# A change to a kernel

A Trainium2 kernel in Tile. Each change is traced through the code before it is run; then its result is given, and at the end why.

## The inputs

From the reference program:

~~~python
D_MODEL = 1024
BATCH = 1
SEQ = 512
DEPTH = 2
DEC_BATCH = 8
DEC_SEQ = 8
PAST_LEN = 4096
PAGE_SIZE = 128
N_MIXERS = 2
N_A = (DEPTH + 1) // 2
N_B = DEPTH // 2
A_WIDTH = 2 * D_MODEL
A_CONV = 3
B_WIDTH = 2 * D_MODEL
B_CONV = 4
B_HEADS = 4
B_DK = B_WIDTH // B_HEADS
B_DV = B_WIDTH // B_HEADS
B_CHUNK = 64
RMS_EPS = 1e-6
LN_EPS = 1e-5
kernel_name = "hybrid_shortconv_mlstm_step"
_drawn_inputs = setup_inputs
def setup_inputs(seed: int = 0) -> dict:
    key = jax.random.key(seed)
    ks = jax.random.split(key, 24)
    f32 = jnp.float32
    def nrm(k, shape, scale):
        return jax.random.normal(k, shape, f32) * scale
    ig_bias = nrm(ks[19], (N_B, B_HEADS), 0.1)
    fg_bias = jnp.linspace(3.0, 6.0, B_HEADS, dtype=f32)[None, :] + nrm(ks[20], (N_B, B_HEADS), 0.01)
    return {
        'x_prompt': nrm(ks[0], (BATCH, SEQ, D_MODEL), 1.0),
        'x_sample': nrm(ks[1], (DEC_BATCH, DEC_SEQ, D_MODEL), 1.0),
        'state_conv_a': nrm(ks[2], (N_A, DEC_BATCH, A_CONV - 1, A_WIDTH), 1.0),
        'state_conv_b': nrm(ks[3], (N_B, DEC_BATCH, B_CONV - 1, B_WIDTH), 1.0),
        'state_C': nrm(ks[4], (N_B, DEC_BATCH, B_HEADS, B_DK, B_DV), B_DK ** -0.5),
        'state_n': nrm(ks[5], (N_B, DEC_BATCH, B_HEADS, B_DK), B_DK ** -0.5),
        'state_m': nrm(ks[6], (N_B, DEC_BATCH, B_HEADS), 1.0),
        'norm_w': 1.0 + nrm(ks[7], (DEPTH, D_MODEL), 0.02),
        'final_norm_w': 1.0 + nrm(ks[8], (D_MODEL,), 0.02),
        'a_w_in': nrm(ks[9], (N_A, D_MODEL, 4 * A_WIDTH), D_MODEL ** -0.5),
        'a_conv_w': nrm(ks[10], (N_A, A_CONV, A_WIDTH), A_CONV ** -0.5),
        'a_w_out': nrm(ks[11], (N_A, A_WIDTH, D_MODEL), A_WIDTH ** -0.5),
        'b_w_in': nrm(ks[12], (N_B, D_MODEL, 2 * B_WIDTH), D_MODEL ** -0.5),
        'b_conv_w': nrm(ks[13], (N_B, B_CONV, B_WIDTH), B_CONV ** -0.5),
        'b_conv_b': nrm(ks[14], (N_B, B_WIDTH), 0.02),
        'b_w_q': nrm(ks[15], (N_B, B_WIDTH, B_HEADS * B_DK), B_WIDTH ** -0.5),
        'b_w_k': nrm(ks[16], (N_B, B_WIDTH, B_HEADS * B_DK), B_WIDTH ** -0.5),
        'b_w_v': nrm(ks[17], (N_B, B_WIDTH, B_HEADS * B_DV), B_WIDTH ** -0.5),
        'b_w_if': nrm(ks[18], (N_B, 3 * B_WIDTH, 2 * B_HEADS), (3 * B_WIDTH) ** -0.5),
        'b_b_if': jnp.concatenate([ig_bias, fg_bias], axis=-1),
        'b_skip': 1.0 + nrm(ks[21], (N_B, B_WIDTH), 0.02),
        'b_onorm_w': 1.0 + nrm(ks[22], (N_B, B_WIDTH), 0.02),
        'b_w_out': nrm(ks[23], (N_B, B_WIDTH, D_MODEL), B_WIDTH ** -0.5),
    }
def setup_inputs(seed=0):
    import zlib
    import numpy as np
    out = dict(_drawn_inputs(seed))
    spreads = {}
    factors = {}
    for name, (base, spread) in spreads.items():
        noise = np.random.default_rng([zlib.crc32(name.encode()), seed]).standard_normal(out[name].shape)
        drawn = base * np.exp(spread * noise) if base else spread * noise
        out[name] = __import__('jax').numpy.asarray(drawn.astype(out[name].dtype))
    for name, factor in factors.items():
        out[name] = (out[name] * factor).astype(out[name].dtype)
    return out
~~~

## The kernel

This version passes the check below. Parts that the changes do not touch are left out, as marked.

~~~python
from collections import deque
from contextlib import ExitStack, nullcontext
import numpy as np
import concourse.bass as bass
from concourse import mybir
F32 = mybir.dt.float32
F32R = mybir.dt.float32r
BF16 = mybir.dt.bfloat16
AF = mybir.ActivationFunctionType
ALU = mybir.AluOpType
PSUM = bass.MemoryType.PSUM
DRAM = bass.MemoryType.DRAM
P = 128
D = 1024
W = 2048
KD = D // P
NW = W // P
NH = 4
NP = 512
NS = 64
NT = NP + NS
# ... lines 22 to 29 left out
    COLS[_name] = _n
    _n += _cnt
NCOL = _n
CST = {}
_n = 0
for _name, _cnt in (("ident", 128), ("ones", 128), ("causal", 128), ("smask", 256), ("sel", 64),
                    ("seln", 4), ("gmask", 4), ("k_low", 1), ("v_low", 1), ("v_one", 2)):
# ... lines 37 to 43 stand in the diff
H0 = 4
H1 = 2
WARM2 = 14
LAG = 6
AHEAD = 2
FH = 2
SECOND = tuple(range(3, 14, 2))
# ... lines 51 to 56 left out
def trunk(tc, io):
    nc = tc.nc
    ctx = ExitStack()
    with ctx:
        act = ctx.enter_context(tc.tile_pool(name="act", bufs=N_SLOT))
        wpool = ctx.enter_context(tc.tile_pool(name="wpool", bufs=2))
        const = ctx.enter_context(tc.tile_pool(name="const", bufs=1))
        small = ctx.enter_context(tc.tile_pool(name="small", bufs=2))
        accs = [None, None]
        bank_tag = ["b1"]
        def accumulators(name, blocks=None):
            for i in (1,) if blocks is None else (1, 0):
                if accs[i] is not None:
                    accs[i][0].close()
                    accs[i] = None
            for i in (0, 1) if blocks else (1,):
                stack = ctx.enter_context(ExitStack())
                accs[i] = stack, stack.enter_context(tc.tile_pool(name=f"{name}{i}", bufs=4, space=PSUM))
        loads = {}
        def load_buffers(tag, name, bufs=None):
            for t in ("C", "raw") if tag == "raw" else ("C",):
                if t in loads:
                    loads.pop(t)[0].close()
            stack = ctx.enter_context(ExitStack())
            loads[tag] = stack, stack.enter_context(tc.tile_pool(name=name, bufs=1)), bufs
        def load_tile(name, tag):
            uid[0] += 1
            return loads[tag][1].tile([P, 2, 512], F32, name=f"{name}{uid[0]}", tag=tag, bufs=loads[tag][2])
        dram = ctx.enter_context(tc.tile_pool(name="dram", bufs=1, space=DRAM))
# ... lines 86 to 95 stand in the diff
            return act.tile([P, n], dt, name=f"{name}{uid[0]}", tag="T")
        def R(n=NT, name="r"):
            return T(n, F32R, name)
        def mm(name="mm"):
            uid[0] += 1
            return accs[1][1].tile([P, 1024], F32, name=f"{name}{uid[0]}", tag="mm", bufs=2)
        def block(name="blk"):
            uid[0] += 1
            return accs[0][1].tile([P, 512], F32, name=f"{name}{uid[0]}", tag="blk", bufs=4)[:, 0:HT]
        def bank(name="b"):
            uid[0] += 1
            return accs[bank_tag[0] == "b1"][1].tile([P, 512], F32, name=f"{name}{uid[0]}", tag=bank_tag[0], bufs=4)
        def S(shape, dt=F32, name="s", bufs=2):
            uid[0] += 1
            return small.tile(shape, dt, name=f"{name}{uid[0]}", tag=name, bufs=bufs)
        def flat(acc, n=NT):
            return acc[:, 256:256 + n]
        load = nc.sync.dma_start
# ... lines 114 to 120 left out
        def c(name, a=0, b=None):
            o, n = CST[name]
            return cst[:, o + a:o + (n if b is None else b)]
        last_hi, last_act = [], [None]
        def split(src, scale=None, n=NT):
            hi, lo = R(n, "hi"), R(n, "lo")
            if scale is None:
                nc.scalar.copy(hi, src)
                nc.vector.tensor_tensor(lo, src, hi.bitcast(F32), ALU.subtract)
            else:
                last_hi[:] = [nc.scalar.activation(hi, src, AF.Copy, scale=scale).ins]
                nc.vector.scalar_tensor_tensor(lo, src, scale, hi.bitcast(F32), ALU.mult, ALU.subtract)
            return hi, lo
        latest = [None]
        def later_load(**kw):
            with tc.issue_after(latest[0]):
                load(**kw)
        work = deque()
        def run(n=1):
            for _ in range(min(n, len(work))):
                work.popleft()()
# ... lines 142 to 147 left out
        def tick(us):
            if clock[1] is not None:
# ... lines 150 to 155 left out
        def weight_tile():
            return load_tile("wr", "raw").rearrange("p a (k x) -> p (a k) x", x=P)
        def split_weights(raw, i, keep=False):
            if keep:
                hi, lo = [R(512, n).rearrange("p (k x) -> p k x", x=P) for n in ("kh", "kl")]
            else:
                uid[0] += 1
                hi = wpool.tile([P, 4, P], F32R, name=f"wh{uid[0]}", tag="hi", bufs=4)
                lo = wpool.tile([P, 4, P], F32R, name=f"wl{uid[0]}", tag="lo", bufs=4)
            last_act[0] = nc.scalar.copy(hi, raw[:, 4 * i:4 * i + 4, :]).ins
            nc.vector.tensor_tensor(lo, raw[:, 4 * i:4 * i + 4, :], hi.bitcast(F32), ALU.subtract)
            return hi, lo
        def raw_weights(chunk):
            raw = weight_tile()
            latest[0] = load(out=raw, in_=io["wts"][chunk]).ins
            return raw
        def weights(chunk, keep=False, raw=None):
            if raw is None:
                raw = raw_weights(chunk)
            return [split_weights(raw, i, keep) for i in range(2)]
        def step(acc, w, xs, k, first, last, parts=HALVES):
            hi, lo = w[k // 4]
            xh, xl = xs[k]
            for p, (a, x) in enumerate(((hi, xh), (hi, xl), (lo, xh))):
# ... lines 180 to 182 left out
        def products(acc, w, xs, first, last, pops=(), parts=HALVES, hook=None):
            fence = nullcontext
            for k in range(8):
                if hook and hook[0] == k:
                    ins = hook[1]()
                    fence = lambda: tc.issue_after(ins)
                with fence():
                    step(acc, w, xs, k, first, last, parts)
                if k in pops:
                    run()
                tick(0.735 if len(parts) == 2 else 0.36)
        def gemm(chunk0, nchunk, xs, pops=()):
            acc = mm("acc")
            for c_ in range(nchunk):
                products(acc, weights(chunk0 + c_), xs[8 * c_:8 * c_ + 8], c_ == 0, c_ == nchunk - 1, pops)
# ... lines 198 to 205 stand in the diff
        def mixed(xa, xb):
            a, b = T(name="fa"), T(name="fb")
            nc.vector.tensor_tensor(a[:, 0:HT], xa[:, 0:HT], xa[:, HT:NT], ALU.subtract)
            nc.vector.tensor_tensor(a[:, HT:NT], xb[:, HT:NT], a[:, 0:HT], ALU.add)
            nc.vector.tensor_tensor(b[:, 0:HT], xa[:, HT:NT], xb[:, HT:NT], ALU.subtract)
            nc.vector.tensor_tensor(b[:, HT:NT], xb[:, 0:HT], a[:, HT:NT], ALU.subtract)
            return split(a), split(b)
        def blocks_of(a, b, b11, xb):
            (ah, al), (bh, bl), (xh, xl) = a, b, xb
            f, g = slice(0, HT), slice(HT, NT)
            return {"t1": (ah[:, f], al[:, f]), "t2": (ah[:, g], al[:, g]), "t3": (bh[:, f], bl[:, f]),
                    "t4": (bh[:, g], bl[:, g]), "b11": b11, "b21": (xh[:, f], xl[:, f]), "b22": (xh[:, g], xl[:, g])}
        def forms(xa, xb):
            a, b = mixed(xa, xb)
            o = R(name="hl")
            nc.scalar.copy(o[:, 0:HT], xa[:, 0:HT])
# ... lines 222 to 277 stand in the diff
                tt(p, p, m5, ALU.subtract)
                tt(o22, o22, p, ALU.add)
                tt(o12, o12, u, ALU.subtract)
                tt(o12, o12, bw, ALU.add)
                tt(o11, o11, bx, ALU.add)
                tt(o21, o21, by, ALU.add)
                return
            if xs is None:
                tt(o22, p, m5, ALU.subtract)
                nc.scalar.copy(o11, bx)
# ... lines 288 to 301 stand in the diff
            tt(o22, o22 if mid else bv, m5, ALU.subtract)
            for go in mid[3:]:
                go()
# ... lines 305 to 332 stand in the diff
            else:
                q = T(name="sq")
                nc.scalar.activation(q, x, AF.Square)
                eng.tensor_tensor(ssq, ssq, q, ALU.add)
        last_diag, last_sum = [], []
        def rms_columns(ssq, b, fast=False):
            n = ssq[0].shape[1] // b
            sums = bank("sums")[0:b, 0:n]
            for j, t in enumerate(ssq):
                for i in range(n):
                    last_sum[:] = [nc.tensor.matmul(sums[:, i:i + 1], t[:, b * i:b * i + b], c("ones", 0, 1), start=(i + j == 0),
                                                    stop=(i == n - 1 and j == len(ssq) - 1), skip_group_check=True).ins]
            m = S([P, 4], name="ms")[0:b, 0:n]
            nc.vector.tensor_scalar(m, sums, 1.0 / D, 1e-6, ALU.mult, ALU.add)
            r = S([P, 4], name="rs")[0:b, 0:n]
            if fast:
                nc.scalar.activation(r, sums, AF.Abs_reciprocal_sqrt, bias=col("eps")[0:b, :], scale=1.0 / D)
                t = S([P, 4], name="ts")[0:b, 0:n]
                nc.vector.scalar_tensor_tensor(t, r, -0.5, m, ALU.mult, ALU.mult)
                nc.vector.tensor_tensor(t, t, r, ALU.mult)
                nc.vector.scalar_tensor_tensor(r, t, 1.5, r, ALU.add, ALU.mult)
# ... lines 354 to 356 left out
        def rms_spread(r):
            b, n = r.shape
            diag = T(b * n, name="diag")[0:b, :].rearrange("p (i t) -> p i t", t=b)
            acc = bank("rms")[:, 0:b * n]
            for i in range(n):
                last_diag[:] = [nc.vector.tensor_scalar(diag[:, i, :], ident[0:b, 0:b], r[:, i:i + 1], None, ALU.mult).ins]
                last_sum[:] = [nc.tensor.matmul(acc[:, b * i:b * i + b], c("ones")[0:b, :], diag[:, i, :],
                                                start=True, stop=True).ins]
            return acc
        def conv_steps(cv, u, ext, taps):
            n = len(taps)
            h = n - 1
            cs = cv[:, NP:NT].rearrange("p (b t) -> p b t", t=8)
            def first():
                nc.scalar.activation(cv, u, AF.Copy, scale=taps[h])
                nc.vector.tensor_copy(ext[:, :, h:h + 8], u[:, NP:NT].rearrange("p (b t) -> p b t", t=8))
            def tap(s):
                nc.vector.scalar_tensor_tensor(cv[:, s:NP], u[:, 0:NP - s], taps[h - s], cv[:, s:NP],
                                               ALU.mult, ALU.add)
                nc.vector.scalar_tensor_tensor(cs, ext[:, :, h - s:h - s + 8], taps[h - s], cs, ALU.mult, ALU.add)
# ... lines 377 to 380 left out
        load(out=cols, in_=io["cols"])
# ... lines 382 to 385 left out
        def warm_up(n):
            b = bank("warm")
            for _ in range(n):
                ins = nc.tensor.matmul(b[:, 0:256], warm[:, 0:128], warm, start=True, stop=True).ins
            return ins
        accumulators("acc0", False)
        load_buffers("raw", "raw0", 4)
        load_buffers("C", "scratch0")
        layer0[0] = True
        warm_up(WARM)
        nc.scalar.preload_act_table_set("silu_and_others")
        xs, h1, w01 = [], [], [[], []]
        raw01 = [weight_tile() for _ in range(2)]
        for k in range(KD):
            x = T(name="x")
            latest[0] = load(out=x, in_=io["xT"][k]).ins
            xs.append(x)
            if k in (0, 3):
                for c_ in range(2):
                    i = 4 * (k // 3)
                    latest[0] = load(out=raw01[c_][:, i:i + 4, :], in_=io["wts"][c_][:, i:i + 4, :]).ins
        acc01 = [mm("acc") for _ in range(2)]
        for k in range(KD):
            h1.append(split(xs[k], col("norm0", k)))
# ... lines 410 to 428 left out
        fs = []
        def first_blocks(j):
            for x, i in ((xs[2 * j], 2 * j), (xs[2 * j + 1], 2 * j + 1)):
                nc.vector.tensor_scalar(x, x, col("norm0", i), None, ALU.mult)
            b11 = [x[:, 0:HT] for x in h1[2 * j]]
            fs.append(blocks_of(*mixed(xs[2 * j], xs[2 * j + 1]), b11, h1[2 * j + 1]))
        raw_product(acc01[0])
        with tc.issue_after(raw_product(acc01[1])):
            w3 = weights(3)
            for k in range(NSQ, KD):
                sumsq(ssq, xs[k], False)
# ... lines 440 to 444 left out
        for i in range(2):
            nc.scalar.copy(rb[:, 288 * i:288 * i + 288], rms_spread(rc[i]))
# ... lines 447 to 449 left out
        cpa = const.tile([P, NW, 2], F32, name="cpa")
# ... lines 451 to 453 left out
        for f in range(NW):
            if f % 4 == 0:
                ext = T(320, name="ext")
                load(out=ext, in_=io["exa"][f // 4])
            ext_f = ext[:, 80 * (f % 4):80 * (f % 4) + 80].rearrange("p (b t) -> p b t", t=10)
            u, cv = T(name="u"), T(name="cv")
            def gated(u=u, c_=cx[0], x=cx[1]):
                nc.vector.tensor_tensor(c_, c_, rb2, ALU.mult)
                nc.vector.tensor_tensor(u, x, c_, ALU.mult)
# ... lines 463 to 465 left out
            work.append(gated)
            work.extend(conv_steps(cv, u, ext_f, [col("ca0", f), col("ca1", f), col("ca2", f)]))
            work.append(saved)
            second = f in SECOND
            if second:
                block_weights(4 * f + 2, 4 * f + 3)
            zb = [raw_weights(4 * f + i) for i in (2, 3)] if f and not second else None
            if f + 1 < NW:
                cx = [T(name="cx") if f < 11 else X(name="cx") for _ in range(2)]
            if f == 0:
                for i in range(2):
                    acc = mm("acc")
                    products(acc, weights(4 + i), h1, True, True)
                    nc.scalar.copy(cx[i], flat(acc))
                    if i:
                        block_weights(8, 9)
# ... lines 482 to 484 left out
                mark(h1[0][0][:, 0:P], h1[0][0][:, 0:HT])
            elif f + 1 < NW:
                block_pair(4 * f + 4, 4 * f + 5, fs, None, *cx, False, pops=1)
            run(len(work))
            if 0 < f < NW - 2:
                block_weights(4 * f + 8, 4 * f + 9)
            def product(i):
                if f == 0:
                    return raws[i]
                acc = mm("acc")
                products(acc, weights(4 * f + i, raw=zb[i - 2]), h1, True, True)
                return flat(acc)
            z = T(name="z")
            if second:
                b_ = T(name="b")
                block_pair(4 * f + 2, 4 * f + 3, fs, None, z, b_, False)
                za = z
            else:
                za = product(2)
            nc.vector.tensor_tensor(z, za, rb, ALU.mult)
            nc.scalar.activation(z, z, AF.Silu)
            nc.vector.tensor_tensor(cv, b_ if second else product(3), cv, ALU.mult)
            nc.vector.tensor_tensor(cv, cv, z, ALU.mult)
# ... lines 508 to 514 stand in the diff
        ssq = T(name="ssq")
        h2 = []
        for m in range(KD):
            acc = gemm(64 + 2 * m, 2, ya)
            x = T(name="x")
            load(out=x, in_=io["xT"][m])
            nc.vector.tensor_tensor(x, flat(acc), x, ALU.add)
            store(out=x1s[m], in_=x)
            h2.append(split(x, col("norm1", m)))
            sumsq(ssq, x, m == 0)
        cpb = const.tile([P, NW, 3], F32, name="cpb")
        xcs = dram.tile([NW, P, NT], F32, name="xcs")
        xm, fm, us = [], [], []
        raws = []
        for f in range(2):
            acc = gemm(80 + f, 1, h2)
            raws.append(T(name="xm"))
            nc.scalar.copy(raws[f], flat(acc))
# ... lines 533 to 535 left out
        for i in range(2):
            nc.scalar.copy(rb[:, 288 * i:288 * i + 288], rms_spread(rc[i]))
        for f in range(NW):
            if f % 4 == 0:
                ext = T(352, name="ext")
                load(out=ext, in_=io["exb"][f // 4])
# ... lines 542 to 545 left out
            else:
                acc = gemm(80 + f, 1, h2)
                u = T(name="xm")
                if f < NW - 2:
                    nc.vector.tensor_tensor(u, flat(acc), rb, ALU.mult)
                else:
                    nc.scalar.copy(u, flat(acc))
                    nc.vector.tensor_tensor(u, u, rb, ALU.mult)
            us.append(u)
            if f >= 8:
                xm.append(split(u))
# ... lines 557 to 559 left out
            def begin(f=f, u=u, ext_f=ext_f, cv=cv):
                cv.append(T(name="xc"))
                cv.extend(conv_steps(cv[0], u, ext_f, [col(f"cb{j}", f) for j in range(4)]))
                cv[1]()
            def end(f=f, u=u, ext=ext, cv=cv):
# ... lines 565 to 567 left out
                if f % 4 == 3:
                    store(out=io["exb_out"][f // 4], in_=ext)
                if f == NW - 1:
                    store(out=io["cpb_out"], in_=cpb)
            slow.extend([begin] + [lambda s=s, cv=cv: cv[s]() for s in (2, 3, 4)] + [end])
            if f >= LAG:
                for _ in range(5):
                    drip()
            if f == NW - 3:
                block_weights(96, 98)
        gacc = T(name="gacc")
        def gates(group, tiles):
            w = S([P, P], name="wif")
            later_load(out=w, in_=io["wif"][group])
            for a, b, _ in HALVES:
# ... lines 583 to 586 left out
                if (a, group) == (0, 0) or (b, group) == (NT, 0):
                    nc.vector.tensor_copy(gacc[:, a:b], g[:, 0:b - a])
                else:
                    nc.vector.tensor_tensor(gacc[:, a:b], g[:, 0:b - a], gacc[:, a:b], ALU.add)
# ... lines 591 to 607 left out
        vps = [dram.tile([P, 4, 512], F32, name=f"vps{h}") for h in range(NH)]
        kps = [dram.tile([4, P, 512], F32, name=f"kps{h}") for h in range(NH)]
        vss = [dram.tile([P, 2, 512], F32, name=f"vss{h}") for h in range(NH)]
        kss = [dram.tile([P, 2, 512], F32, name=f"kss{h}") for h in range(NH)]
        xc, fc = [], []
        accumulators("acc1")
        bank_tag[0] = "b1"
        mark(xm[0][0][:, 0:P], xm[0][0][:, 0:HT])
        def later_tile(f):
            x = T(name="x")
            later_load(out=x, in_=xcs[f])
            return x
        def mixed_blocks(j):
            fc.append(forms(later_tile(2 * j), later_tile(2 * j + 1)))
        for h in range(NH):
            vt = []
            for dt in (0, 2):
                f = 4 * h + dt
                pair = [T(name="v") for _ in range(2)]
                gemm_pair(96 + 2 * f, 98 + 2 * f, fm, xm, *pair, mid=[lambda j=j: mixed_blocks(j) for j in range(4)] if f == NW - 2 else None,
                          then=(100 + 2 * f, 102 + 2 * f) if f < NW - 2 else (176, 178))
                for i, v in enumerate(pair):
                    vt.append(v)
                    dup = T(256, name="dup")
# ... lines 632 to 643 stand in the diff
                st["qn"] = S([P, P], name="qn", bufs=3)
                nc.gpsimd.memset(st["qn"], 0.0)
            t = S([P, 64], name="qm")
            v = [a.rearrange("p (u g t) -> p u g t", u=2, t=8) for a in (q[:, NP:NT], t)]
            o = st["qn"].rearrange("p (g x) -> p g x", x=32)
            nc.gpsimd.tensor_tensor(v[1], v[0], nst[:, st["h"], :, dt, :].unsqueeze(3).broadcast_to([P, 2, 4, 8]), ALU.mult)
            for u in range(2):
                d = o[:, :, 8 * u:8 * u + 8]
                if dt:
                    nc.gpsimd.tensor_tensor(d, d, v[1][:, u], ALU.add)
                else:
                    nc.gpsimd.tensor_copy(d, v[1][:, u])
        later_load(out=nst.rearrange("p h u d g -> p (h u d g)"), in_=io["nst"])
        def unit(h, u, dt):
            uid[0] += 1
            halves = []
            for i in range(2):
                t = load_tile("c", "C")
                later_load(out=t, in_=io["cs"][(h * 2 + u) * 4 + dt][:, 2 * i:2 * i + 2])
                halves.append(t)
            return halves
        def query_state(st, ct, i):
# ... lines 666 to 672 left out
            if i == 7:
                pn = bank("qn")
                nc.tensor.matmul(pn[:, 0:1], st["qn"], c("ones", 0, 1), start=True, stop=True)
                qc = T(513, name="qc")
                nc.scalar.copy(qc[:, 0:512], st["q"])
                nc.vector.tensor_copy(qc[:, 512:513], pn[:, 0:1])
                qcs[st["h"]] = qc
        def scores(st, dt):
            if dt == 0:
                st["s"] = [bank("s") for _ in range(3)]
            sb = st["s"]
            kh, kl = split(st["kt"][dt][:, 0:NP], n=NP)
            qh, ql = split(st["qt"][dt][:, 0:NP], n=NP)
            for p, (a, b) in enumerate(((kh, qh), (kh, ql), (kl, qh))):
# ... lines 687 to 690 left out
                nc.tensor.matmul(sb[1][:, 384:512], a[:, 384:512], b[:, 384:512], start=False, stop=ends["stop"],
                                 skip_group_check=True)
        def sample_scores(st, u):
            sb = st["s"]
            for dt in range(4):
                nc.tensor.matmul(sb[2][:, 256 + 128 * u:384 + 128 * u],
                                 st["kd"][dt // 2][:, 256 * (dt % 2) + 128 * u:256 * (dt % 2) + 128 * u + 128],
                                 st["qp"][dt // 2][:, dt % 2, 128 * u:128 * u + 128], start=(dt == 0), stop=(dt == 3))
            if u == 1:
                ss = [T(512, name="S") for _ in range(3)]
# ... lines 701 to 708 stand in the diff
        def second_norm(ms):
            for m in ms:
                nc.vector.scalar_tensor_tensor(xs[m], xs[m], col("norm1", m), rb, ALU.mult, ALU.mult)
                h2.append(split(xs[m]))
        h2 = []
        heads = [dict(h=h, kt=[], qt=[], kd=[], qp=[]) for h in range(NH)]
        order = [4 * h + dt for h in (3, 0, 1, 2) for dt in range(4)]
        for h in (3, 0, 1, 2):
            st = heads[h]
            for dt in range(4):
                f = 4 * h + dt
                k, q = T(name="k"), T(name="q")
                def next_stage():
                    for m in range(KD):
                        x = T(name="x")
                        load(out=x, in_=x1s[m])
                        xs.append(x)
                    run(len(work))
# ... lines 727 to 735 stand in the diff
                dup = st["kd"][-1][:, 256 * (dt % 2):256 * (dt % 2) + 256]
                spread(k, dup)
                work.append(lambda k=k, dup=dup, h=h, dt=dt: by_token(
                    k, dup, KSCALE, kps[h][dt].rearrange("p (i d) -> p i d", d=128),
                    kss[h][:, :, 128 * dt:128 * dt + 128]))
                last_q = last_act[0]
# ... lines 742 to 751 left out
            work.append(lambda h=h, t=st["kt"]: gates(4 + h, t))
            work.append(lambda h=h, t=st["qt"]: gates(8 + h, t))
            if h == 2:
                break
            work.extend(lambda st=st, dt=dt: scores(st, dt) for dt in range(4))
            work.extend(lambda st=st, u=u: sample_scores(st, u) for u in range(2))
            if h in (3, 0, 1):
                work.extend(lambda h=h, i=i: query_state(heads[h], unit(h, *divmod(i, 4)), i) for i in range(8))
        accumulators("acc2", False)
        load_buffers("raw", "raw2", 2)
        load_buffers("C", "states2", 6)
        zs = {h: [] for h in range(NH)}
        def z_tile(pops=()):
            f = sum(len(x) for x in zs.values())
            acc = gemm(192 + f, 1, h2, pops)
# ... lines 767 to 769 left out
            else:
                nc.scalar.copy(z, flat(acc))
            zs[f // 4].append(z)
        table, last_silu, raw_z = [], [], []
        def silu(out, src):
            with tc.issue_after(table[0]):
                last_silu[:] = [nc.scalar.activation(out, src, AF.Silu).ins]
        def silu_table():
            with tc.issue_after(last_exp[0].ins):
                table.append(nc.scalar.preload_act_table_set("silu_and_others").ins)
            raw_z.extend(t for h in range(NH) for t in zs[h])
        keep = T(name="keep")
        load(out=keep[0:16, :], in_=io["keep"])
# ... lines 783 to 787 left out
        rows = [T(name=n)[0:16, :] for n in ("ig", "fg", "t1", "lf")] + [R(name="Rs")[0:16, :] for _ in range(2)]
        rows += [R(128, name="Rp")[0:16, :] for _ in range(2)] + [T(512, name="bun"), T(384, name="bs"), T(256, name="sm")[0:16, :]]
# ... lines 790 to 792 left out
        for t in rows[4:8]:
            nc.scalar.activation(t, keep[0:16, 0:t.shape[1]], AF.Copy, scale=0.0)
        def gate_rows():
            ig, fg, t1, lf, Rh, Rl, bh, bl, bun, bs, sm = rows
            B, M, Rr = fg, t1, lf
            for a, b, _ in HALVES:
                g = bank("gs")
                nc.tensor.matmul(g[0:64, 0:b - a], c("sel"), gacc[:, a:b], start=True, stop=True)
                nc.vector.tensor_scalar(fg[:, a:b], g[32:48, 0:b - a], g16[:, 1:2], None, ALU.add)
                nc.vector.tensor_scalar(ig[:, a:b], g[0:16, 0:b - a], g16[:, 0:1], None, ALU.add)
            nc.vector.scalar_tensor_tensor(t1, fg, -1.0, fg, ALU.mult, ALU.max)
            nc.scalar.activation(t1, t1, AF.Exp, scale=-1.0)
            nc.vector.tensor_scalar(lf, t1, 1.0, None, ALU.add)
            nc.vector.scalar_tensor_tensor(t1, lf, 1.0, t1, ALU.subtract, ALU.subtract)
            nc.scalar.activation(lf, lf, AF.Ln)
            nc.vector.tensor_tensor(t1, lf, t1, ALU.subtract)
            nc.vector.scalar_tensor_tensor(lf, fg, 0.0, t1, ALU.min, ALU.subtract)
            nc.vector.tensor_tensor_scan(B, keep[0:16, :], lf, 0.0, ALU.mult, ALU.add)
            nc.vector.tensor_tensor_scan(M[:, 0:NP], lf[:, 0:NP], ig[:, 0:NP], 0.0, ALU.add, ALU.max)
            for b in range(8):
                s = slice(NP + 8 * b, NP + 8 * b + 8)
                nc.vector.tensor_tensor_scan(M[:, s], lf[:, s], ig[:, s], g16[:, 2 + b:3 + b], ALU.add, ALU.max)
# ... lines 815 to 894 left out
        def stack(src, scale, lows, out):
            hi = R(512, "sth")[:, 0:src.shape[1]]
# ... lines 897 to 901 left out
        def fetch(name, *srcs, n=512):
            fetched[name] = []
            for src in srcs:
                t = T(n, name="ld")
                load(out=t, in_=src)
                fetched[name].append(t)
# ... lines 908 to 937 left out
        behind = []
# ... lines 939 to 946 left out
        def store_half(after=None):
            while behind:
                n, t = behind.pop(0)
                h, u, dt = units[n // 2]
                ins = store(out=io["cs_out"][(h * 2 + u) * 4 + dt][:, 2 * (n % 2):2 * (n % 2) + 2], in_=t).ins
                if after is not None:
                    tc.add_manual_dep(ins, after.name, mybir.DependencyInfo(mybir.DependencyClass.NoSync,
                                                                            mybir.DependencyReason.DATA))
        def piece(n):
# ... lines 956 to 976 left out
            for j in range(2):
                r = bank("r")
                nc.tensor.matmul(r, kst[2 * i + j][:, 128 * dt:128 * dt + 128], vst[:, 0:512], start=True, stop=True)
                ins = nc.vector.scalar_tensor_tensor(ct[:, j, :], ct[:, j, :], dec[:, o + j:o + j + 1], r,
# ... lines 981 to 1009 left out
        def weighted_keys(h, dt):
            t, = fetched.pop(("k", h, dt))
            hi, lo = R(512, "hi"), R(512, "lo")
# ... lines 1013 to 1049 left out
        def head_norm(h):
            nums = heads[h]["nums"]
            mv = S([P, 5, 2], name="mv")
            ln = S([P, 6, 5], name="ln")
            md, rq, vv, sc, em, tt = [ln[:, i, :] for i in range(6)]
            for i in range(5):
                st6 = S([P, 6], name="st6")
# ... lines 1057 to 1065 left out
            nc.vector.tensor_scalar(vv, vv, 1e-5, None, ALU.add)
            nc.gpsimd.tensor_tensor(sc, vv, half_[:, 0:5], ALU.pow)
            nc.vector.tensor_tensor(sc, sc, rq, ALU.mult)
            nc.vector.scalar_tensor_tensor(tt, mv[:, :, 0], -1.0, sc, ALU.mult, ALU.mult)
            for i in range(5):
                if i % 2:
                    nc.scalar.activation(nums[i][:, 0:512], nums[i][:, 0:512], AF.Identity, bias=tt[:, i:i + 1],
# ... lines 1073 to 1076 left out
        y2 = [None] * NW
        def head_out(h, et):
# ... lines 1079 to 1082 left out
            if et == 0:
# ... lines 1084 to 1086 left out
                for i in range(4):
                    y2[f + i] = T(name="y2")
                    nc.scalar.activation(
                        y2[f + i][:, NP:NT].rearrange("p (u g t) -> p u g t", u=2, t=8),
# ... lines 1091 to 1097 left out
            x, = fetched.pop(("x", f))
            z = zs[h][et]
            nc.vector.scalar_tensor_tensor(o, x, col("skip", f), o, ALU.mult, ALU.add)
            nc.vector.tensor_tensor(o, o, z, ALU.mult)
            y2[f] = o
        def split_out(f):
            y2[f] = split(y2[f])
        def final_state(h, dt):
# ... lines 1106 to 1111 left out
            nc.scalar.copy(t, flat(acc, 514))
            store_act(out=io["cp_out"][4 * h + dt], in_=t)
        def fetch_keys(h, dt):
            fetch(("k", h, dt), kps[h][dt])
        x2 = []
        def fetch_x(m):
            fetch(("x1", m), x1s[m], n=NT)
        def first_half(m, pops=()):
            if m + 1 < KD:
                fetch_x(m + 1)
            x, = fetched.pop(("x1", m))
            acc = mm("acc")
            products(acc, weights(208 + 2 * m), y2[0:8], True, True, pops)
            nc.vector.tensor_tensor(x, flat(acc), x, ALU.add)
            x2.append(x)
# ... lines 1127 to 1132 stand in the diff
        fetch(("ks", 2, 0), kss[2][:, 0, :])
        load_half(0)
        load_half(1)
        gate_rows()
        st = heads[2]
        work.extend(lambda dt=dt: scores(st, dt) for dt in range(4))
        work.extend(lambda u=u: sample_scores(st, u) for u in range(2))
# ... lines 1140 to 1143 left out
        work.append(gate_columns)
        z_tile((4,))
        clock[:] = EARLY, EARLY
        for jt in range(4):
            prep_values(0, jt)
        for dt in range(2):
            fetch_keys(0, dt)
        def decays(h):
# ... lines 1152 to 1157 stand in the diff
        for h in range(NH):
            for it in range(4):
                numerators(h, it)
                run(h == 3)
            if h == 3:
                for m in range(FH, FH + FI):
                    first_half(m)
            for dt in range(2):
# ... lines 1166 to 1172 stand in the diff
            if h < 3 and "vst" not in heads[h + 1] and ("vs", h + 1) not in fetched:
                fetch_stack(h + 1)
            if h == 0:
                decays(2)
                z_tile((1, 3, 5))
            for dt in range(4):
# ... lines 1179 to 1186 left out
            for f in range(4 * h, 4 * h + 4):
                fetch(("x", f), xcs[f], n=NT)
# ... lines 1189 to 1196 left out
            else:
                preps(h + 1)
                if h == 2:
                    work.extend(lambda f=f: split_out(f) for f in range(4, 8))
# ... lines 1201 to 1209 left out
            work.extend(lambda h=h, et=et: head_out(h, et) for et in range(4))
            z_tile((0, 1, 2, 3, 4, 5, 6, 7))
            if h == 2:
                work.append(lambda: "vst" in heads[3] or value_stack(3))
                work.extend(lambda f=f: split_out(f) for f in range(8, 12))
# ... lines 1215 to 1217 left out
        run(len(work))
        for m in range(FH + FI, 4):
            first_half(m)
        work.extend(lambda et=et: head_out(3, et) for et in range(4))
        work.extend(lambda f=f: split_out(f) for f in range(12, 16))
        for m in range(4, KD):
            first_half(m, (0, 3, 6))
        run(len(work))
        with tc.issue_after(last_silu[0]):
            nc.scalar.preload_act_table_set("abs_reciprocal_sqrt_and_small")
        cuts = [slice(0, 320), slice(320, NT)]
        ssq = T(name="ssq")
        sq = [None, None]
        def second_half(m, w, parts, hook=None):
# ... lines 1232 to 1234 left out
            for i in parts:
                x = x2[m][:, cuts[i]]
                n = x.shape[1]
                nc.vector.tensor_tensor(x, acc[:, 512 * i:512 * i + n], x, ALU.add)
                sq[i] = ssq[:, cuts[i]] if m == 0 else T(n, name="sq")
                nc.scalar.activation(sq[i], x, AF.Square)
                if 0 < m < KD - 1:
                    nc.vector.tensor_tensor(ssq[:, cuts[i]], ssq[:, cuts[i]], sq[i], ALU.add)
# ... lines 1243 to 1318 left out
def _arrays(a):
# ... lines 1320 to 1325 left out
    wts = np.concatenate([t.reshape(-1, P, KD, P) for t in (
# ... lines 1327 to 1368 left out
def _results(r):
# ... lines 1370 to 1372 left out
    C = r["cs_out"].reshape(4, 2, 4, P, 4, 512).transpose(1, 4, 0, 2, 3, 5).reshape(8, NH, 512, 512)
# ... lines 1374 to 1399 left out
~~~

## The check

Each version is built for the chip and then run in the instruction-level simulator with its race detector on. The run must end, and the outputs must be finite and agree with the reference within bounds. A version can fail by a data race, a semaphore race, a deadlock, NaN or inf, wrong values, a read of memory that it has not written, or a refusal by the build. The simulator fills memory that was never written with NaN and refuses most reads of bytes that still belong to an earlier tile. Tile gives a tile its slot at its first write; tiles of one tag take their slots in the order in which the code first writes them, while other ready work may be reordered; a deadlock over slots is found when the kernel is built.

## Change 1, to the kernel above

~~~diff
--- before.py
+++ after.py
@@ -37,7 +37,7 @@
     CST[_name] = (_n, _cnt)
     _n += _cnt
 NCST = _n
-N_SLOT = 72
+N_SLOT = 70
 HT = NT // 2
 PACE = 3.45
 NSQ = 4
@@ -86,10 +86,12 @@
         uid = [0]
         layer0 = [False]
         def X(n=NT, name="x"):
-            if not layer0[0]:
+            uid[0] += 1
+            if layer0[0]:
+                return loads["C"][1].tile([P, n], F32, name=f"{name}{uid[0]}", tag="X", bufs=7)
+            if name == "pu":
                 return T(n, name=name)
-            uid[0] += 1
-            return loads["C"][1].tile([P, n], F32, name=f"{name}{uid[0]}", tag="X", bufs=7)
+            return loads["C"][1].tile([P, n], F32, name=f"{name}{uid[0]}", tag=name, bufs=3 if name == "ws" else 1)
         def T(n=NT, dt=F32, name="t"):
             uid[0] += 1
             SLOTS[f"{name}{uid[0]}"] = n
@@ -198,8 +200,9 @@
             return acc
         def parts_of(src):
             uid[0] += 1
-            hi = wpool.tile([P, 4, P], F32R, name=f"wh{uid[0]}", tag="hi", bufs=4)
-            lo = wpool.tile([P, 4, P], F32R, name=f"wl{uid[0]}", tag="lo", bufs=4)
+            n = src.shape[1]
+            hi, lo = [wpool.tile([P, n, P], F32R, name=f"w{t[0]}{uid[0]}", tag=t if n == 4 else t[0] + "x",
+                                 bufs=4 if n == 4 else 2) for t in ("hi", "lo")]
             last_act[0] = nc.scalar.copy(hi, src).ins
             nc.vector.tensor_tensor(lo, src, hi.bitcast(F32), ALU.subtract)
             return hi, lo
@@ -222,56 +225,73 @@
             nc.vector.tensor_tensor(o[:, HT:NT], xa[:, 0:HT], o[:, 0:HT].bitcast(F32), ALU.subtract)
             return blocks_of(a, b, (o[:, 0:HT], o[:, HT:NT]), split(xb))
         ahead_of = {}
-        def block_weights(c1, c2):
-            r1, r2 = weight_tile(), weight_tile()
-            for r, c_ in ((r1, c1), (r2, c2)):
-                latest[0] = load(out=r, in_=io["wts"][c_]).ins
-            a11, a12, a21, a22 = [r[:, i:8:2, :] for r in (r1, r2) for i in range(2)]
-            s1, s2 = [X(512, name="ws").rearrange("p (k x) -> p k x", x=P) for _ in range(2)]
+        def block_sums(r1, r2, n):
+            a11, a12, a21, a22 = [r[:, i:n:2, :] for r in (r1, r2) for i in range(2)]
+            s1, s2 = ([X(512, name="ws").rearrange("p (k x) -> p k x", x=P) for _ in range(2)] if n == 8 else
+                      X(512, name="ws").rearrange("p (s k x) -> s p k x", s=2, x=P))
             nc.vector.tensor_tensor(s1, a21, a22, ALU.add)
             nc.vector.tensor_tensor(s2, s1, a11, ALU.add)
-            ahead_of[c1, c2] = a11, a12, a21, a22, s1, s2
-        def block_pair(c1, c2, fs, xs, out1, out2, add, mid=None, then=None, pops=0):
-            a11, a12, a21, a22, s1, s2 = ahead_of.pop((c1, c2))
+            return a11, a12, a21, a22, s1, s2
+        def block_weights(c1, c2, six=False):
+            groups, behind = [], []
+            for i in range(1 + six):
+                r1, r2 = weight_tile(), weight_tile()
+                for r, c_ in ((r1, c1 + i), (r2, c2 + i)):
+                    latest[0] = load(out=r, in_=io["wts"][c_]).ins
+                groups.append(block_sums(r1, r2, (8, 4)[i]))
+                behind = [r1, r2] if i else []
+            ahead_of[c1, c2] = groups, behind
+        def block_pair(c1, c2, fs, xs, out1, out2, add, mid=None, then=None, pops=0, groups=None,
+                       behind=()):
+            if groups is None:
+                groups, behind = ahead_of.pop((c1, c2))
+            a11, a12, a21, a22, s1, s2 = range(6)
+            fs = [fs[0:4], fs[4:6]]
             o11, o12, o21, o22 = out1[:, 0:HT], out1[:, HT:NT], out2[:, 0:HT], out2[:, HT:NT]
             pu = X(name="pu")
             p, u = pu[:, 0:HT], pu[:, HT:NT]
             tt = nc.vector.tensor_tensor
-            def product(bank_, w, form, start):
-                for j in range(4):
-                    hi, lo = fs[j][form]
-                    for i, (a, x) in enumerate(((w[0], hi), (w[0], lo), (w[1], hi))):
-                        nc.tensor.matmul(bank_, a[:, j, :], x, start=(start and j == 0 and i == 0), stop=(j == 3 and i == 2),
-                                         skip_group_check=True)
+            def product(bank_, block_, form, start):
+                ws = [parts_of(g[block_]) for g in groups]
+                for n, (w, g) in enumerate(zip(ws, fs)):
+                    for j, forms_ in enumerate(g):
+                        hi, lo = forms_[form]
+                        for i, (a, x) in enumerate(((w[0], hi), (w[0], lo), (w[1], hi))):
+                            nc.tensor.matmul(bank_, a[:, j, :], x, start=(start and n + j + i == 0),
+                                             stop=(n == len(groups) - 1 and j == len(g) - 1 and i == 2), skip_group_check=True)
+            def add_up(out, block_):
+                for g in groups:
+                    tt(g[out], g[out], g[block_], ALU.add)
             bx = block("p1")
-            product(bx, parts_of(a11), "b11", True)
+            product(bx, a11, "b11", True)
             by = block("p6")
             nc.scalar.activation(by, bx, AF.Copy, scale=-1.0)
             run(pops)
             bw = block("p5")
-            product(bw, parts_of(s1), "t1", True)
+            product(bw, s1, "t1", True)
             m5 = X(HT, name="m5")
             nc.scalar.copy(m5, bw)
             run(pops)
-            product(by, parts_of(s2), "t2", False)
+            product(by, s2, "t2", False)
             nc.scalar.copy(u, by)
-            tt(s2, s2, a12, ALU.add)
-            product(bx, parts_of(a12), "b21", False)
-            tt(a21, a21, a11, ALU.add)
+            add_up(s2, a12)
+            product(bx, a12, "b21", False)
+            add_up(a21, a11)
             run(pops)
-            product(by, parts_of(a21), "t3", False)
+            product(by, a21, "t3", False)
             if xs is None or add:
                 nc.scalar.copy(p, by)
             else:
                 bv = block("p7")
                 nc.scalar.copy(bv, by)
-            product(bw, parts_of(s2), "b22", False)
+            product(bw, s2, "b22", False)
             run(pops)
-            product(by, parts_of(a22), "t4", False)
+            product(by, a22, "t4", False)
             run(pops)
             mid = list(mid or ())
             for go in mid[0:2]:
                 go()
+            wx = [parts_of(r[:, 4:8, :]) for r in behind]
             if then:
                 block_weights(*then)
             if add:
@@ -288,14 +308,14 @@
                 tt(o12, bw, u, ALU.subtract)
                 nc.scalar.copy(o21, by)
                 return
-            plain(bx, bw, c1 + 1, xs, None)
+            plain(bx, bw, c1 + 1, xs, None, wx[0:1])
             nc.scalar.copy(o11, bx)
             if mid:
                 nc.scalar.copy(o12, bw)
             tt(o12, o12 if mid else bw, u, ALU.subtract)
             for go in mid[2:3]:
                 go()
-            plain(by, bv, c2 + 1, xs, None)
+            plain(by, bv, c2 + 1, xs, None, wx[1:2])
             nc.scalar.copy(o21, by)
             if mid:
                 nc.scalar.copy(o22, bv)
@@ -305,28 +325,32 @@
         def mark(w, x):
             for b in [block("mark") for _ in range(4)]:
                 nc.tensor.matmul(b, w, x, start=True, stop=True)
-        def plain(ba, bb, chunk, xs, start):
-            w = weights(chunk)
-            for k in range(8):
+        def plain(ba, bb, chunk, xs, start, w=()):
+            w = w or weights(chunk)
+            n = 4 * len(w)
+            for k in range(n):
                 (hi, lo), (xh, xl) = w[k // 4], xs[k]
                 for i, (a, x) in enumerate(((hi, xh), (hi, xl), (lo, xh))):
                     for b, t in ((ba, 0), (bb, HT)):
-                        new = start if t == 0 or start is None else True
-                        nc.tensor.matmul(b, a[:, k % 4, :], x[:, t:t + HT], start=bool(new) and k == 0 and i == 0,
-                                         stop=(k == 7 and i == 2), skip_group_check=True)
+                        nc.tensor.matmul(b, a[:, k % 4, :], x[:, t:t + HT], start=bool(start) and k == 0 and i == 0,
+                                         stop=(k == n - 1 and i == 2), skip_group_check=True)
                 if k % 2:
                     run()
                     drip()
-        def gemm_pair(c1, c2, fs, xs, out1, out2, plain_first=False, mid=None, then=None):
+        def gemm_pair(c1, c2, fs, xs, out1, out2, mid=None, then=None, pops=0):
             if (c1, c2) not in ahead_of:
                 block_weights(c1, c2)
-            if plain_first:
-                for c_, o in ((c1, out1), (c2, out2)):
-                    ba, bb = block(), block()
-                    plain(ba, bb, c_ + 1, xs, True)
-                    nc.scalar.copy(o[:, 0:HT], ba)
-                    nc.scalar.copy(o[:, HT:NT], bb)
-            block_pair(c1, c2, fs, xs, out1, out2, plain_first, mid, then)
+            block_pair(c1, c2, fs, xs, out1, out2, False, mid, then, pops)
+        def gemm_first(c1, c2, fs, xs, out1, out2, mid, then):
+            groups, _ = ahead_of.pop((c1, c2))
+            behind = [raw_weights(c_ + 1) for c_ in (c1, c2)]
+            for r, c_, o in zip(behind, (c1, c2), (out1, out2)):
+                ba, bb = block(), block()
+                plain(ba, bb, c_ + 1, xs, True, [parts_of(r[:, 4:8, :])])
+                nc.scalar.copy(o[:, 0:HT], ba)
+                nc.scalar.copy(o[:, HT:NT], bb)
+            block_pair(c1, c2, fs, None, out1, out2, True, mid, groups=groups[:1])
+            block_pair(c1, c2, fs[4:6], None, out1, out2, True, then=then, groups=[block_sums(*behind, 4)])
         def sumsq(ssq, x, first, eng=nc.vector):
             if first:
                 nc.scalar.activation(ssq, x, AF.Square)
@@ -508,7 +532,7 @@
             ya.append(split(cv))
             if f % 4 == 3:
                 store(out=io["exa_out"][f // 4], in_=ext)
-        load_buffers("C", "states1", 4)
+        load_buffers("C", "states1", 2)
         layer0[0] = False
         store(out=io["cpa_out"], in_=cpa)
         x1s = dram.tile([KD, P, NT], F32, name="x1s")
@@ -632,12 +656,13 @@
                     spread(v, dup)
                     s = slice(128 * (dt + i), 128 * (dt + i) + 128)
                     work.append(lambda v=v, dup=dup, h=h, s=s: by_token(v, dup, 1.0, vps[h][:, :, s], vss[h][:, :, s]))
-                if 4 <= f < 12:
-                    work.extend(lambda f=8 + f - 4 + i: xc.append(split(later_tile(f))) for i in range(2))
+                if f in (8, 10):
+                    work.extend(lambda f=f + 4 + i: xc.append(split(later_tile(f))) for i in range(2))
             work.append(lambda h=h, vt=vt: gates(h, vt))
         assert not slow
         Sc, qcs = {}, {}
-        far = [dram.tile([P, 512], F32, name=f"far{i}") for i in range(3)]
+        FAR = (3, 0, 1)
+        far = {h: [dram.tile([P, 512], F32, name=f"far{h}{i}") for i in range(3)] for h in FAR}
         nst = const.tile([P, NH, 2, 4, 4], F32, name="nst")
         def query_norm(st, dt, q):
             if dt == 0:
@@ -701,8 +726,8 @@
                 nc.scalar.activation(ss[0], sb[0], AF.Copy, scale=KSCALE)
                 nc.vector.tensor_scalar(ss[1], sb[1], KSCALE, None, ALU.mult)
                 nc.scalar.activation(ss[2], sb[2], AF.Copy, scale=KSCALE)
-                if st["h"] == 3:
-                    for t, d in zip(ss, far):
+                if st["h"] in far:
+                    for t, d in zip(ss, far[st["h"]]):
                         store(out=d, in_=t)
                 else:
                     Sc[st["h"]] = ss
@@ -727,9 +752,11 @@
                     second_norm(range(KD))
                 if (h, dt) == (2, 3):
                     xs = []
-                gemm_pair(128 + 4 * f, 130 + 4 * f, fc, xc, k, q, plain_first=(h, dt) == (3, 0),
-                          mid=[next_stage] if (h, dt) == (2, 3) else None,
-                          then=next(((128 + 4 * g, 130 + 4 * g) for i, g in enumerate(order) if i and order[i - 1] == f), None))
+                then = next(((128 + 4 * g, 130 + 4 * g, True) for i, g in enumerate(order) if i and order[i - 1] == f), None)
+                if (h, dt) == (3, 0):
+                    gemm_first(128 + 4 * f, 130 + 4 * f, fc, xc, k, q, [lambda j=j: mixed_blocks(j) for j in (4, 5)], then)
+                else:
+                    gemm_pair(128 + 4 * f, 130 + 4 * f, fc, xc, k, q, mid=[next_stage] if (h, dt) == (2, 3) else None, then=then, pops=1)
                 st["kt"].append(k)
                 if dt % 2 == 0:
                     st["kd"].append(T(512, name="kd"))
@@ -1127,6 +1154,8 @@
         with tc.issue_after(last_q):
             nc.scalar.preload_act_table_set("natural_log_exp_and_others")
         run(len(work))
+        if 0 in far:
+            fetch(("S", 0), *far[0])
         fetch_values(0)
         fetch_stack(0)
         fetch_stack(2)
@@ -1152,6 +1181,8 @@
             work.extend(lambda t=t: decay_scores(h, t) for t in range(3))
         decays(0)
         z_tile((1, 3, 5))
+        if 1 in far:
+            fetch(("S", 1), *far[1])
         decays(1)
         work.extend(lambda t=t: prep_scores(0, t) for t in range(4))
         z_tile((0, 1, 2, 3, 4, 5, 6))
@@ -1166,7 +1197,7 @@
                 weighted_keys(h, dt)
                 fetch_keys(h, dt + 2)
             if h == 0:
-                fetch(("S", 3), *far)
+                fetch(("S", 3), *far[3])
             if h in (0, 3):
                 sample_numerators(h)
                 head_norm(h)
~~~

### Trace

1. The hunks, in order.
   - `N_SLOT` goes from 72 to 70 (tag "T").
   - `X()` outside layer 0 now takes tiles from `loads["C"][1]`: tag "ws" with 3 bufs, other names with 1; "pu" stays in `T`.
   - `parts_of` takes `n = src.shape[1]`: tags "hi"/"lo" with 4 bufs for n == 4, else "hx"/"lx" with 2 bufs.
   - `block_weights` becomes `block_sums` plus an optional second group (`six`), with `behind` raw tiles.
   - `block_pair` loops over groups; `plain` accepts ready weights.
   - `gemm_pair` loses `plain_first`; `gemm_first` is new.
   - "states1" goes from 4 to 2 buffers. xc splits are queued at f = 8 and 10 only.
   - `far` becomes a dict over heads 3, 0, 1, with fetches before use.

2. Shapes in `block_sums`. For n = 8, `r[:, 0:8:2, :]` has 4 k-blocks, as before, and `s1`, `s2` are two [P,4,128] views of two tiles. For n = 4, `r[:, 0:4:2, :]` has 2 blocks. One 512-wide tile is viewed as "p (s k x) -> s p k x" with s=2, x=128, hence k=2; unpacking gives two [P,2,128] views. The adds have equal shapes. `X(512, ...)` returns the tile itself, as before. Closed.

3. Algebra of the second group. The chunk pair is `c1+1`, `c2+1`; k-blocks 0..3 of them are global blocks 8..11. `fs[4:6]` must hold forms for x pairs (8,9) and (10,11). Remaining blocks 4..7 are global 12..15, handled by `plain` with `parts_of(r[:, 4:8, :])` and `xs[k]`, k in 0..3. Before, `xc` held tiles 8..15, with `8+f-4+i` for f = 4, 6, 8, 10. Now f in (8,10) gives `f+4+i` = 12, 13, 14, 15. So `xc[0..3]` are 12..15, which matches. `fc` holds j = 0..3 from `mixed_blocks` at f == NW-2, and j = 4, 5 come in `gemm_first`.

4. When does `fc` grow relative to its slice? `gemm_first` calls `block_pair(c1, c2, fs, None, ..., mid, groups=groups[:1])`. Inside, `fs = [fs[0:4], fs[4:6]]` copies 4 forms; `zip(ws, fs)` uses only the first. `mid` then appends j = 4, 5 to `fc` (the same list object). The next call passes `fs[4:6]`, evaluated after, giving 2 forms; inside it becomes `[two, []]`, and zip with one group uses the two. The stop test uses `len(g) - 1` = 1. Closed by the argument order.

5. Does layer 0 and the V phase still work with one group? There `fs` holds 4 or fewer pairs: layer 0 `fs` has j = 0..3, `fm` likewise. `groups` has length 1, `len(groups) - 1` is 0, so stop falls at j = 3, i = 2. `behind` is [], hence `wx` is []. In the V phase `plain(bx, bw, c1+1, xs, None, wx[0:1])` gets [], falsy, so `weights(chunk)` loads 8 blocks with `xm` of 8. Closed.

6. Start flags in `plain`. Old: `new` is False for t==0 when start is None, and for t=HT is `start is None → start`, so None; when start is True both start. The new `bool(start)` gives the same for None and True. For six-group pairs, the bits of bx and bw were set by the earlier products, and `bv` was seeded by a ScalarE copy in the passing code.

7. The `bv` seed: `bv = block("p7")`, `nc.scalar.copy(bv, by)`, then matmuls with start False. The PSUM page of the Trainium skill says the add happens where the bit is set. `mark(...)` sets those bits over all four "blk" banks with start=True on 0:HT, the same columns. Does `gemm_first` disturb this? It uses `block()` twice for each of two products, with start=True on full 0:HT; bits of the columns end set. Rotation of four tiles stays. In the two `block_pair` calls `add` is True, so no "p7"; three blocks each, all written first with start=True or, for `by`, seeded by scalar copy. `by` bits are set by earlier matmuls in the same columns. Closed.

8. The add path run twice. Outputs: plain copies into o, then call one adds, call two adds again. The add tail ends in `return`, accumulating `o22`, `o12`, `o11`, `o21` from their own values. `if xs is None or add` copies `p` from `by`. The head of the tail is unchanged and served `xs` with add before; xs is now None. The tail's `if add:` comes before `if xs is None`. Both add contributions are sums, so the result is sound.

9. Slots of "raw". `load_buffers("raw","raw0",4)` is never reopened until "raw2", so four [P,2,512] tiles serve. In `block_weights(six)`: group 0 takes r1, r2; group 1 takes two more; all four are filled. In the following `block_pair`, `mid` runs, then `wx` reads `behind`, then `then` allocates four more. Their readers are all issued earlier: `product(a22)` and the `wx` parts precede. Ordinary `weights()` between? With `wx` present `plain` loads nothing, and `gates` uses "wif". Inside `run(...)` calls during the pair nothing printed takes weight tiles; `query_state` uses "c" in "C". At the last pair `mid=[next_stage]` runs the work, then `wx`. Closed for the visible lines.

10. `gemm_first` raw use: `ahead_of` holds the group from `then (176, 178)`. f of (3,0) is 12, 128+48 = 176, 178: matched. That was loaded without six, two raw tiles; `behind` takes two more, four in total. `parts_of(r[:,4:8,:])` reads them, and `block_sums(*behind, 4)` is evaluated in the second call. The first call has then=None, so no new raw tile intervenes. Closed.

11. "hi"/"lo"/"hx"/"lx". Each `product` of a six pair now allocates one 4-wide and one 2-wide pair. Between allocation and use nothing waits on a third. `wx` makes two 4-wide pairs held while `then` loads and `plain(bx...)`, `plain(by...)` run. Inside `plain` are `run()` and `drip()`. Work items allocating "hi" would need four bufs: two are held, two remain; any extra is queued after the held one whose readers come later in order. Work items `split`, `scores`, `gates`, `by_token` use "T" or small tiles. Closed.

12. "ws" with 3 bufs: a six pair takes s1, s2 plus the second group's tile, 3 in all. `then` inside the pair is after the last product of s2 in every group, so rotation waits only on earlier reads. In `gemm_first`, group one has two and `block_sums(*behind,4)` a third; then `block_weights(then, six)` takes three more after products. Closed. "m5" has 1 buf: the next m5 write follows the tail's reads.

13. Where is `loads["C"]` during `X()`? `states1` was opened with bufs=2, and "states2" replaces it. Are "ws" and "m5" live then? The last pair has `then` None. Closing with live readers is ordered by Tile's releases. Is the first call after layer 0 inside "states1"? `block_weights(96, 98)` at f = NW-3 comes after; yes. The "c" tiles carry tag "C", bufs=2: `unit` takes two halves at once, consumed by `query_state` in the same lambda. Two slots suffice.

14. Space. "states1": before, 4×4096 = 16384 bytes. Now 8192 + ws 3×2048 + m5 1152 = 15488. "hx"/"lx": 4×1024 = 4096 new in wpool. T: two fewer at NT×4 = 2304, or 4608 saved. Net -512 outside the scoped pool. During layer 0, scratch0 "X" is unchanged, and T and wpool together change by -512. The "raw2"/"states2" period changes by -512. SBUF is not exceeded if padding stays at these multiples of 32 bytes.

15. T slots, 70. "xc" hi/lo drops from 16 to 8 tiles, but `forms` for j = 4, 5 adds a, b splits (4), hl (1), xb split (2): 7 each, 14, for a peak of 42+8 = 50 against 28+16 = 44 before. ws/m5 leave T (3 fewer), and `far` for heads 0 and 1 releases 3 tiles each. In the (3,0) stage: 8 + 42 = 50, k and q 2, pu 1, V work remnants: vt 4, dup, and `xm`'s 16 and `fm`'s 28 whose readers have finished. Later peak at h = 2: 50, kt 4 + qt 4, kd and qp 4, earlier qcs 3, gacc, rb, k/q. About 69 plus pu, the query copy and split temporaries. Before (44 base): Sc for 0 and 1 added 6, ws 2, m5 1. So the change is +6 −6 −3 = −3 against −2 slots. At head 3 the base rises by 6 but only the ws/m5 drop applies; occupancy there is lower by the missing qcs and Sc. `next_stage` adds 8 x tiles at (2,3) while `fc` still has to serve the `wx` plain pass; `fc` itself is free by then, since all products precede `mid`.

16. Is the T count deadlock-prone in the final stage? `fetch(("S",0), *far[0])` puts 3 tiles in T before `gate_rows`, as `Sc[0]` occupied before, and `far[1]` comes later. The readers: `decays(0)` enqueues `decay_scores(h, t)`, and a separate `work.extend` enqueues `prep_scores`. They must read `fetched` S for h in 0, 1. The old code for h = 3 fetched `("S", 3)`; the unseen consumer may test `h == 3` or membership. The diff leaves those lines unchanged (most of 815 to 1049 left out), so a consumer keyed on `("S", h) in fetched` or on absence from `Sc` would work; one keyed on h == 3 would raise a KeyError. The lines are not printed.

17. DRAM order for `far`: stores at u == 1 and fetches after `run(len(work))` are tracked by Tile on the DRAM tiles. Head 2 still keeps `Sc[2]`. Head 3's scores were stored long before. The fetch at h == 0 uses `far[3]`. Closed.

18. `mid` in the V call: `[... for j in range(4)]` runs `go` 0, 1 before `wx`, 2 between the plains, 3 after. In `gemm_first` the two-entry `mid` runs `mid[0:2]` before the add tail. `tt(p, p, m5)` in that tail is unaffected. `xcs` tiles 8..11 were stored earlier (`assert not slow`). Closed.

19. Weighing. Index math, accumulation flags, the four raw slots and the three "ws" slots all close on printed lines. The riskiest new access is the `behind` raw tiles read by `wx`, closed by the placement of `wx` before `block_weights(*then)`. What remains is T-slot pressure at 70, which would appear as a build-time deadlock, and the unprinted consumer of `("S", h)`. The forecast is a pass, with a slot deadlock as the main alternative.

Verdict before the run: it passes the check (chance of passing: 77 in 100).

### Result

The version passed the check.

## Why change 1 passed

A near version deadlocked:

~~~text
DeadlockException: Deadlock detected!
Tile qn1828_13969 (needed by I-13970, InstMemset from kernel.py::664) is waiting for a slot of tag 'qn' of pool 'small' (bufs=3); all of that tag's slots are held by qn1292_10078, qn1454_11317, qn1641_12638.
Tile wr1180_9467 (needed by I-9468, InstDMACopy from kernel.py::170) is waiting for a slot of tag 'raw' of pool 'raw0' (bufs=4); all of that tag's slots are held by wr1173_9452, wr1174_9453, wr1175_9454, wr1176_9455.
Tile wh1278_9998 (needed by I-10000, InstTensorCopy from kernel.py::204) is waiting for a slot of tag 'hx' of pool 'wpool' (bufs=2); all of that tag's slots are held by wh1273_9973, wh1276_9986.
[cut]
~~~

From that version to this one (the hunks that bear on the fault; 4 others are left out):

~~~diff
--- before.py
+++ after.py
@@ -333,10 +338,11 @@
                     run()
                     drip()
-        def gemm_pair(c1, c2, fs, xs, out1, out2, mid=None, then=None):
+        def gemm_pair(c1, c2, fs, xs, out1, out2, mid=None, then=None, pops=0):
             if (c1, c2) not in ahead_of:
                 block_weights(c1, c2)
-            block_pair(c1, c2, fs, xs, out1, out2, False, mid, then)
+            block_pair(c1, c2, fs, xs, out1, out2, False, mid, then, pops)
         def gemm_first(c1, c2, fs, xs, out1, out2, mid, then):
-            groups, behind = ahead_of.pop((c1, c2))
+            groups, _ = ahead_of.pop((c1, c2))
+            behind = [raw_weights(c_ + 1) for c_ in (c1, c2)]
             for r, c_, o in zip(behind, (c1, c2), (out1, out2)):
                 ba, bb = block(), block()
@@ -345,5 +351,5 @@
                 nc.scalar.copy(o[:, HT:NT], bb)
             block_pair(c1, c2, fs, None, out1, out2, True, mid, groups=groups[:1])
-            block_pair(c1, c2, fs[4:6], None, out1, out2, True, then=then, groups=groups[1:])
+            block_pair(c1, c2, fs[4:6], None, out1, out2, True, then=then, groups=[block_sums(*behind, 4)])
         def sumsq(ssq, x, first, eng=nc.vector):
             if first:
@@ -644,5 +650,5 @@
                 pair = [T(name="v") for _ in range(2)]
                 gemm_pair(96 + 2 * f, 98 + 2 * f, fm, xm, *pair, mid=[lambda j=j: mixed_blocks(j) for j in range(4)] if f == NW - 2 else None,
-                          then=(100 + 2 * f, 102 + 2 * f) if f < NW - 2 else (176, 178, True))
+                          then=(100 + 2 * f, 102 + 2 * f) if f < NW - 2 else (176, 178))
                 for i, v in enumerate(pair):
                     vt.append(v)
~~~

The tightest place is the four "raw" slots at the hand-over from the V pairs to `gemm_first`. In the last V pair `behind` is empty, so after `block_weights(*then)` both `plain` calls still run `weights(chunk)`, each loading another raw tile. This version passes `(176, 178)`: two tiles are kept and two slots remain for those loads. Only later does `behind = [raw_weights(c_ + 1) for c_ in (c1, c2)]` take the second group's two tiles, summed by `groups=[block_sums(*behind, 4)]`.

The near version passed `(176, 178, True)`. Its `block_weights` is in a hunk left out, but the names fit four `weight_tile()` calls in a row for wr1173 to wr1176 and three "ws" tiles for 1177 to 1179 (the version above would name two "ws" tiles between its raw pairs). wr1180 is then the load of the first `plain`. All four holders are released only by reads in `gemm_first`, which is written after that `plain`. Each holder is read there through 4-wide "hi" and "lo" tiles. Tiles of one tag are first written in code order, so those copies come after the "hi" and "lo" copies of that `plain`, which need wr1180, and the wait closes on itself. The "hx" and "qn" entries are likely later work caught behind it; the message is cut. The rule, a slot is reused only after its tile's readers, comes from the code and the message.

In six-block pairs `wx` is split before `then`, and `plain` loads nothing.

On a chip. No chip run of this version is shown, and a pass in the simulator leaves that open.

The trace in hindsight. The forecast was right. Steps 9 and 10 came nearest: they counted four raw slots inside six-block pairs and in `gemm_first`. Neither counted the two `weights(chunk)` loads of the last V pair after `block_weights(176, 178)`, though step 5 had noted that `plain` loads there, so the real risk was only partly closed.

Step 15 is false at "About 69": its listed terms, 50 + 8 + 4 + 3 + 2 + 2, give 69, but k and q already stand in `kt` and `qt`, which leaves 67. It therefore did not show that 70 slots suffice; the pass settles that. Its remark that `fc` still has to serve the `wx` plain pass is false too: that pass reads `xc` (passed as `xs`), and `fc` serves only the products before `mid`. Step 6 has a harmless slip: for t == 0 with `start` None the old `new` is None, not False, and `bool(new)` is False either way. The consumer of `("S", h)` in step 16 rested on left-out lines, and the pass settles that doubt too.

To carry over. When a prefetch for the next stage is widened or moved, count its held tiles together with every load of the same tag that the current stage still writes after it, not only the loads of the stage that uses them.
